# A change to a kernel

A Trainium2 kernel in raw Bass. Each change is traced through the code before it is run; then its result is given, and at the end why.

## The inputs

From the reference program:

~~~python
D_MODEL = 1024
BATCH = 1
SEQ = 256
DEPTH = 2
MEM_LEN = 256
GROUP_WIDTH = D_MODEL // 2
D_MIX = 3 * GROUP_WIDTH
MOBA_HEAD_DIM = 64
MOBA_HEADS = GROUP_WIDTH // MOBA_HEAD_DIM
MOBA_BLOCK = 256
MOBA_TOPK = 3
MOBA_Q_CHUNK = 16
HGRN_HEAD_DIM = 128
HGRN_HEADS = GROUP_WIDTH // HGRN_HEAD_DIM
HGRN_CHUNK = 64
MEM_HEAD_DIM = 128
MEM_HEADS = GROUP_WIDTH // MEM_HEAD_DIM
ROPE_THETA = 500000.0
ROPE_DIM = MOBA_HEAD_DIM // 4
NORM_EPS = 1e-6
IN_COLS = 3 * GROUP_WIDTH + 3 * GROUP_WIDTH + GROUP_WIDTH + D_MIX
CHUNK = 64
RMS_EPS = 1e-6
DN_HEADS = 4
DN_DK = 128
DN_DV = 128
DN_CONV = 4
DN_QKV = 2 * DN_HEADS * DN_DK + DN_HEADS * DN_DV
DN_VAL = DN_HEADS * DN_DV
RET_HEADS = 4
RET_DK = 128
RET_DV = 128
RET_QK = RET_HEADS * RET_DK
RET_VAL = RET_HEADS * RET_DV
ROPE_BASE = 10000.0
GN_EPS = 1e-5
POOL_WINDOWS = (2, 4, 8, 16)
POOL_GROUPS = 4
POOL_GROUP = 128
POOL_WIDTH = POOL_GROUPS * POOL_GROUP
N_BRANCH = 3
D_FF = -(-8 * D_MODEL // (3 * 256)) * 256
def setup_inputs(seed=0):
    out = dict(first_inputs(seed))
    for name, value in second_inputs(seed + 1).items():
        if name != "x":
            out[name + "_2"] = value
    return out
def setup_inputs(seed=0):
    import zlib
    import numpy as np
    out = dict(_drawn_inputs(seed))
    spreads = {}
    factors = {'moba_q_norm': 8.0,
     'moba_k_norm': 8.0,
     'hgrn_o_norm': 3.495,
     'mem_norm_g': 8.0,
     'mem_q_norm': 8.0,
     'mem_k_norm': 8.0,
     'hgrn_lb_logits': 3.122,
     'dn_out_norm_2': 3.759,
     'ret_out_norm_2': 3.28}
    for name, (base, spread) in spreads.items():
        noise = np.random.default_rng([zlib.crc32(name.encode()), seed]).standard_normal(out[name].shape)
        drawn = base * np.exp(spread * noise) if base else spread * noise
        out[name] = __import__('jax').numpy.asarray(drawn.astype(out[name].dtype))
    for name, factor in factors.items():
        out[name] = (out[name] * factor).astype(out[name].dtype)
    return out
~~~

## The kernel

This version passes the check below. Parts that the changes do not touch are left out, as marked.

~~~python
import numpy as np
import concourse.bass as bass
from concourse import mybir
from contextlib import ExitStack
P = 128
S = 256
TT = S // P
D = 1024
KD = D // P
DEPTH = 2
G = D // 2
MEM = 256
# ... lines 13 to 20 left out
SLOTS = 4
# ... lines 22 to 109 left out
STEPS = PRE + [f"A{l}.{s}" for l in range(DEPTH) for s in ORDER_1] + [f"B{l}.{s}" for l in range(DEPTH) for s in ORDER_2]
STEP_NO = {s: n for n, s in enumerate(STEPS)}
# ... lines 112 to 127 left out
    for g, (_, k) in enumerate(GROUPS):
# ... lines 129 to 135 left out
UNITS = weight_units()
# ... lines 137 to 144 left out
PART_K = 2
# ... lines 146 to 148 left out
def parts_until(u):
    return sum(1 for v, _, _ in PARTS if v <= u)
# ... lines 151 to 155 left out
    return max(u for u, (g, _, _) in enumerate(UNITS) if g == GROUP_NO[group])
def first_unit(group):
    return min(u for u, (g, _, _) in enumerate(UNITS) if g == GROUP_NO[group])
def mixer_program(nc, w, out):
    F = mybir.dt.float32
# ... lines 161 to 165 left out
    with ctx:
        def sb(name, shape, dt=F):
            return ctx.enter_context(nc.sbuf_tensor(name, shape, dt))
        def sem(name):
            return ctx.enter_context(nc.semaphore(name))
# ... lines 171 to 184 left out
        small = sb("small", [P, 512])
# ... lines 186 to 204 left out
        def region(at, *shape):
            n = int(np.prod(shape))
            assert at + n <= ARENA
            v = arena[:, at:at + n]
            if len(shape) == 1:
                return v
            names = "abcd"[:len(shape)]
            return v.rearrange(f"p ({' '.join(names)}) -> p {' '.join(names)}",
                               **{c: s for c, s in zip(names[:-1], shape[:-1])})
        R1 = {g: 1024 * n for n, g in enumerate(["QH", "FH", "IH", "QA", "KA", "VA", "QM", "Z0", "Z1", "Z2", "KM", "VM"])}
# ... lines 215 to 222 left out
        a_QT, a_KT, a_S, a_PT, a_o, a_hi = take(2048), take(1024), take(3072), take(3072), take(1024), take(2048)
        assert at <= ARENA, at
        mem_hat = region(a_memh, TT, KD, P)
        mem_s = region(a_memT, TT, KD, P)
# ... lines 227 to 267 left out
        g_mp, g_fp = region(b_e + 2048, D), region(b_gf, D)
# ... lines 269 to 271 left out
            v = early_turns[:, (n - 1) * P:n * P] if n < 3 else late_turns[:, (n - 3) * P:(n - 2) * P]
            return v[:, None, :].to_broadcast([P, NH, P])
        xs2 = region(b_e, TT, D)
        sq2 = region(b_e, 2048)
        sg = region(b_tmp, 2, 2, S)
# ... lines 277 to 282 stand in the diff
        mix_hT_hi = part("mix_hT_hi", b_tmp, TT, KD, P)
        mix_hT_rest = nc.alloc_sbuf_tensor_at("mix_hT_rest", [P, TT, KD, P], FR, offset=hT_byte)
        first_hi = [part("first_hi0", a_hi, UNIT_K, F32_COLS),
                    nc.alloc_sbuf_tensor_at("first_hi1", [P, UNIT_K, F32_COLS], FR, offset=const_byte + 4 * CONST_AT["cos"][0])]
        assert CONST_AT["ret_decay"][0] - CONST_AT["cos"][0] == UNIT_K * F32_COLS
        out_hi = [part(f"out_hi{i}", at_, UNIT_K, F32_COLS) for i, at_ in enumerate((a_qs, a_km))]
        mem_hi, mem_rest = part("mem_hi", a_PT, TT, KD, P), part("mem_rest", a_memT, TT, KD, P)
        first_hT_hi = part("first_hT_hi", R1["QH"], TT, KD, P)
        final_hi = part("final_hi", R1["QH"], UNIT_K, F32_COLS)
        first_hT_rest = nc.alloc_sbuf_tensor_at("first_hT_rest", [P, TT, KD, P], FR, offset=hT_byte)
        gated_hi = [part(f"gated_hi{j}", R1[g], TT, 4, P) for j, g in enumerate(("QA", "VM", "QM"))]
        gated_rest = [part(f"gated_rest{j}", R1[f"Z{j}"], TT, 4, P) for j in range(3)]
        hT_hi, hT_rest = part("hT_hi", R2["V"], TT, KD, P), part("hT_rest", R2["RQ"], TT, KD, P)
        hid_hi, hid_rest = part("hid_hi", R2["RV"], FF_G, 2, S), part("hid_rest", R2["RV"] + FF_G * 2 * S, FF_G, 2, S)
        assert R2["RV"] + 2 * FF_G * 2 * S <= b_x + 2048 and b_kt + 2048 <= b_qd
        mres = region(R2["Q"], TT, D)
        po_hi, po_rest = part("po_hi", R2["K"], 4, S), part("po_rest", R2["PU"], 4, S)
        ret_hi, ret_rest = part("ret_hi", R2["RV"], TT, 4, P), part("ret_rest", R2["RQ"], TT, 4, P)
        dn_hi, dn_rest = part("dn_hi", R2["RG"], TT, 4, P), part("dn_rest", R2["Q"], TT, 4, P)
        sum_hi = [part(f"sum_hi{j}", R2[f"G{4 + j}"], TT, 4, P) for j in range(2)]
        sum_rest = [part(f"sum_rest{j}", R2[f"G{2 + j}"], TT, 4, P) for j in range(2)]
        def reg(blk, g):
            return region((R1 if blk == "A" else R2)[g], TT, F32_COLS)
        def heads(v, n=NH):
            return v.rearrange("p t (h d) -> p (t h) d", h=n)
        gp = ctx.enter_context(nc.psum_tensor("gp", [P, 4, F32_COLS], F))
# ... lines 309 to 314 stand in the diff
        step_read = [sem(f"step_read{i}") for i in range(4)]
        pow_asked, pow_given = sem("pow_asked"), sem("pow_given")
        v_chain, a_chain = sem("v_chain"), sem("a_chain")
        out_done = sem("out_done")
        w_rounded, w_split = sem("w_rounded"), sem("w_split")
        named = {}
        pow_widths = []
        def sig(name):
            if name not in named:
                named[name] = sem(name)
            return named[name]
        def computed(step):
            return step_done, STEP_NO[step] + 1
        def read_out(step):
            return step_read[STEP_NO[step] % 4], STEP_NO[step] // 4 + 1
        def bank(step, *dims):
            v = mp[:, STEP_NO[step] % 4]
            if len(dims) == 2:
                n = dims[0] * dims[1]
                return v[:, 0:n].rearrange("p (a b) -> p a b", a=dims[0])
            return v[:, 0:dims[0]] if dims else v
# ... lines 336 to 398 left out
        def unit_loads(u):
            g, k0, nk = UNITS[u]
            name = GROUPS[g][0]
            l, n = int(name[1]), name[3:]
            def piece(src, c0, width=F32_COLS, to=0):
                return (wt[:, u % SLOTS, 0:nk, to:to + width],
                        src[l, k0 * P:(k0 + nk) * P, c0:c0 + width].rearrange("(k p) n -> p k n", p=P))
            if name[0] == "A":
                if n in ("KM", "VM"):
                    return [piece(w["w_mem_kv"], 0 if n == "KM" else G)]
                if n[0] == "O":
                    return [piece(w["w_out"], G * int(n[1]))]
                return [piece(w["w_in"], COL_1[n])]
            if n in COL_2:
                return [piece(w["w_in_2"], COL_2[n])]
            j = int(n[-1]) if n[0] != "F" else int(n[1:])
            if n[0] == "B":
                return [piece(w[{"P": "w_branch_pool_2", "R": "w_branch_ret_2", "D": "w_branch_dn_2"}[n[1]]], G * j)]
            if n[0] == "M":
                return [piece(w["w_out_2"], G * j)]
            if n[0] == "F":
                return [piece(w["ffn_gate_2"], 256 * j, 256), piece(w["ffn_up_2"], 256 * j, 256, 256)]
            return [piece(w["ffn_down_2"], G * j)]
        slot_total = [0] * SLOTS
        unit_value = []
        for u in range(len(UNITS)):
            slot_total[u % SLOTS] += 16 * len(unit_loads(u))
            unit_value.append(slot_total[u % SLOTS])
        @block.sync
        def _(sp):
# ... lines 429 to 435 stand in the diff
                                      ("lb", "hgrn_lb_logits"), ("pool_scale", "pool_scale_2")):
                        r0, k = COL_A[name]
                        sp.dma_start(small[r0:r0 + DEPTH * k, 0:P], w[src].rearrange("l (k p) -> (l k) p", p=P)).then_inc(loaded["rows"], 16)
                    sp.dma_start(small[0:TAP_ROWS, P:2 * P], w["dn_conv_2"].rearrange("l w (k p) -> (l w k) p", p=P)).then_inc(loaded["rows_b"], 16)
                    for name, src in (("ret_g", "ret_out_norm_2"), ("do_g", "dn_out_norm_2"), ("mq_g", "mem_q_norm"), ("mk_g", "mem_k_norm"),
                                      ("ho_g", "hgrn_o_norm")):
                        r0, k = COL_B[name]
                        sp.dma_start(small[r0:r0 + DEPTH * k, P:2 * P], w[src].rearrange("l (k p) -> (l k) p", p=P)).then_inc(loaded["rows_b"], 16)
                if u == SLOTS:
                    for c0, c1 in ((P, CONST_AT["cos"][0]), (CONST_AT["ret_decay"][0], CONST_AT["inv_freq"][0])):
                        sp.dma_start(const[:, c0:c1], w["shape_constants"][:, c0:c1]).then_inc(loaded["const"], 16)
                    c0 = LATER_AT["lower"][0]
                    sp.dma_start(flips, w["shape_constants"][:, c0:c0 + 2 * P]).then_inc(loaded["flips"], 16)
                    sp.dma_start(pos[:, :], w["positions"][0].rearrange("(t p) -> p t", p=P), allow_slow_non_contiguous=True).then_inc(loaded["gain1"], 16)
                    sp.dma_start(C("inv_freq"), w["shape_constants"][:, CONST_AT["inv_freq"][0]:CONST_COLS]).then_inc(loaded["gain1"], 16)
                    for l in range(DEPTH):
                        for dst, src in ((g_qk[:, l, 0], "moba_q_norm"), (g_qk[:, l, 1], "moba_k_norm"), (a_log[:, l], "dn_A_log_2"),
                                         (dt_bias[:, l], "dn_dt_bias_2")):
                            sp.dma_start(dst, w[src][l:l + 1].to_broadcast([P, dst.shape[1]])).then_inc(loaded["gain1"], 16)
                        sp.dma_start(w_ba[:, l], w["w_in_2"][l, :, BA_COL:BA_COL + 8].rearrange("(k p) n -> p k n", p=P)).then_inc(loaded["ba"], 16)
                if u >= SLOTS:
                    sp.wait_ge(w_used, halves_until(u - SLOTS))
                if u == last_unit(f"A{DEPTH - 1}.O1") + SLOTS:
                    c0 = LATER_AT["lower"][0]
                    sp.dma_start(lower, w["shape_constants"][:, c0:c0 + P]).then_inc(loaded["lower"], 16)
                if u == last_unit(f"A{DEPTH - 1}.O1") + 2 * SLOTS + 1:
                    c0 = LATER_AT["turn"][0]
                    for dst, c1 in ((early_turns, c0), (late_turns, c0 + 2 * P)):
                        sp.dma_start(dst, w["shape_constants"][:, c1:c1 + dst.shape[1]]).then_inc(loaded["masks"], 16)
                if u == last_unit(f"A{DEPTH - 1}.O1") + 2 * SLOTS:
                    c0, c1 = CONST_AT["cos"][0], CONST_AT["ret_decay"][0]
                    sp.dma_start(const[:, c0:c1], w["shape_constants"][:, c0:c1]).then_inc(loaded["const2"], 16)
                for dst, src in unit_loads(u):
                    sp.dma_start(dst, src).then_inc(w_loaded[u % SLOTS], 16)
            for t in range(TT):
                sp.wait_ge(sig("x_tile"), 2 * (3 * DEPTH) - TT + t + 1)
                sp.dma_start(out[0, t * P:(t + 1) * P, :], x[:, t, :]).then_inc(out_done, 16)
            sp.wait_ge(out_done, 16 * TT)
        @block.tensor
        def _(pe):
            state = {"unit": 0, "step": 0}
            def begin(step, *waits):
                n = STEP_NO[step]
                assert n == state["step"], (step, STEPS[state["step"]])
                state["step"] += 1
                if n >= 4:
                    pe.wait_ge(step_read[n % 4], n // 4)
                for wait in waits:
                    pe.wait_ge(*wait)
            def end(ins):
                ins.then_inc(step_done, 1)
            def transposes(step, tiles, *waits):
                begin(step, *waits)
# ... lines 489 to 501 stand in the diff
                        for c in range(4):
                            o = group_bank(group, c // 2)[:, S * (c % 2):S * (c % 2) + S]
                            for i, (a, b) in enumerate(((hi, h_hi), (hi, h_rest), (rest, h_hi))):
                                last = nc.tensor.matmul(o, a[:, k, P * c:P * c + P], b[:, :, k0 + k, :],
                                                        start=(k0 + k == 0 and c % 2 == 0 and i == 0),
                                                        stop=(k0 + k == KD - 1 and i == 2), skip_group_check=True)
                else:
                    for t in t_range:
                        if tile_ready is not None:
                            pe.wait_ge(*tile_ready(t))
# ... lines 512 to 518 stand in the diff
            def split_units(group, count, halfway=None, tile_ready=None):
                for _ in range(count):
                    u = state["unit"]
                    g, k0, _ = UNITS[u]
                    assert GROUPS[g][0] == group
                    state["unit"] += 1
                    if k0 == k_ends(group)[0] and g >= 2:
                        pe.wait_ge(group_read[g % 2], g // 2)
                    for n in range(parts_until(u - 1), parts_until(u)):
                        if halfway is not None and n > parts_until(u - 1):
                            halfway()
                        split_part(n, range(TT), tile_ready).then_inc(w_used, 1)
            def split_tail(count, between={}, signal=True, banks_of=None):
                first = state["unit"]
                state["unit"] += count
                for t in range(TT):
                    for u in range(first, first + count):
                        g, k0, _ = UNITS[u]
# ... lines 537 to 543 left out
                        for n in range(parts_until(u - 1), parts_until(u)):
# ... lines 545 to 547 left out
                            if t == TT - 1:
                                last.then_inc(w_used, 1)
                        if t == 0 and signal and GROUPS[g][0][3:] in ("M0", "O0") and u == last_unit(GROUPS[g][0]):
                            last.then_inc(sig("first_half"), 1)
                    if t == 0 and signal:
                        last.then_inc(sig("first_tile"), 1)
            def tile_transposes(prefix, n, t):
                src, ready = (x, (sig("x_tile"), 2 * (n - 1) + t + 1)) if prefix[3:] == "fT" else (xs2, (sig("x_normed"), 2 * n + t + 1))
                for i in (2 * t, 2 * t + 1):
                    transposes(f"{prefix}{i}", [src[:, t, (4 * (i % 2) + j) * P:(4 * (i % 2) + j + 1) * P] for j in range(4)], ready)
# ... lines 558 to 560 left out
            def rows_first(prefix, n):
                tile_taken(prefix, 0)
                def banks_of(g):
                    if n == DEPTH:
                        return sig("x_tile"), 2 * (n - 1) + 1
                    return sig("tile0_read"), 2 * (n - DEPTH - 1) + 1 + g - GROUP_NO[GROUPS[UNITS[state["unit"] - SLOTS][0]][0]]
                split_tail(SLOTS, {(0, 2 if prefix[3:] == "fT" else 3): lambda: tile_transposes(prefix, n, 1), (1, 0): lambda: tile_taken(prefix, 1)},
                           signal=False, banks_of=banks_of)
            def x_transposes(names, src, n):
                for i in range(4):
# ... lines 571 to 595 stand in the diff
                split_units(s("FH"), 2)
                for t in range(TT):
                    transposes(s(f"kmT{t}"), [reg("A", "KM")[:, t, P * j:P * j + P] for j in range(4)], (sig("km_normed"), l + 1))
                for g in ("QH", "IH"):
                    split_units(s(g), 2)
# ... lines 601 to 612 left out
                def flip_values():
                    begin(s("ihr"), (loaded["flips"], 16))
# ... lines 615 to 895 left out
            assert state["unit"] == len(UNITS) and state["step"] == len(STEPS)
        @block.scalar
        def _(act):
# ... lines 899 to 903 left out
            def move(name, func=ACT.Copy, dst=None):
                act.wait_ge(*summed(name))
                dst = reg(name[0], name[3:]) if dst is None else dst
                nc.scalar.activation(dst, group_banks(name), func).then_inc(group_read[GROUP_NO[name] % 2], 1)
            def move_memory(name):
                act.wait_ge(*summed(name))
                for t in range(TT):
                    ins = nc.scalar.activation(reg("A", name[3:])[:, t], group_bank(name, t), ACT.Copy, scale=small[:, 504 + t:505 + t])
                ins.then_inc(group_read[GROUP_NO[name] % 2], 1)
            rounded = [0]
# ... lines 914 to 920 stand in the diff
                    elif GROUPS[UNITS[u][0]][0] in SPLIT_A:
                        n = first_index(u)
                        if n in (24, 25):
                            act.wait_ge(*computed(f"A{GROUPS[UNITS[u][0]][0][1]}.hg8"))
                        elif n > 25 or (u > n and n < 2):
                            act.wait_ge(*part_used(u - 4, k))
                        elif u >= 2:
                            act.wait_ge(*part_used(u - 2, k))
                    elif i is not None and i >= MIX_HI:
                        mixer = MIX_UNITS[int(GROUPS[UNITS[u][0]][0][1])]
                        if i < 2 * MIX_HI:
                            act.wait_ge(w_used, halves_until(mixer[0] - 1))
                        else:
                            act.wait_ge(*part_used(mixer[i - 2 * MIX_HI if i < 3 * MIX_HI else i - MIX_HI], k))
                    nc.scalar.activation(rounded_part(u)[:, k:k + nk, :], wt[:, u % SLOTS, k:k + nk, :], ACT.Copy)\
                        .then_inc(w_rounded, 1)
                    rounded[0] += 1
            def x_square(n, t, junk):
                if n > 0:
# ... lines 940 to 955 stand in the diff
                    round_weights(parts_until(first_unit(s("KM")) + i))
                def evacuate(step, dst, src, scale=1.0):
                    act.wait_ge(*computed(s(step)))
                    nc.scalar.activation(dst, src, ACT.Copy, scale=scale).then_inc(step_read[STEP_NO[s(step)] % 4], 1)
                def y_rounded(j):
                    for t in range(TT):
                        act.wait_ge(*computed(s(f"yT{2 * j + t}")))
                        scale = 1.0 if j != 1 else col_b("ho_g", l)
                        nc.scalar.activation(gated_hi[j][:, t], bank(s(f"yT{2 * j + t}"), 4, P), ACT.Copy, scale=scale).then_inc(sig("y_rounded"), 1)
                def gate_sigmoid(j):
                    act.wait_ge(*taken(s(f"Z{j}")))
                    if j == 2:
                        act.wait_ge(*computed(s("ms3")))
# ... lines 969 to 982 left out
                def attn_exp(h0):
                    act.wait_ge(sig("attn_max"), 2 * l + h0 // 4 + 1)
                    for h in range(h0, h0 + 4):
                        for t in range(TT):
                            sc = sco[:, h, 0:P] if t == 0 else sco[:, h, P:3 * P]
                            nc.scalar.activation(sc, sc, ACT.Exp, bias=small[:, 368 + 8 * t + h:369 + 8 * t + h],
                                                 accum_out=small[:, 384 + 8 * t + h:385 + 8 * t + h]).then_inc(sig("attn_probs"), 1)
                def mem_exp():
                    for h in range(NH):
                        act.wait_ge(sig("mem_max"), NH * l + h + 1)
                        for t in range(TT):
                            ins = nc.scalar.activation(msc[:, h, t, :], bank(s(f"ms{h}"), TT, MEM)[:, t, :], ACT.Exp, scale=P ** -0.5,
                                                       bias=small[:, 400 + 4 * t + h:401 + 4 * t + h],
                                                       accum_out=small[:, 408 + 4 * t + h:409 + 4 * t + h])
                        ins.then_inc(step_read[STEP_NO[s(f"ms{h}")] % 4], 1)
                if l == 0:
                    act.wait_ge(loaded["x"], 16)
# ... lines 1000 to 1011 stand in the diff
                    act.wait_ge(*read_out(s(f"xT{2 * t + 1}")))
                    nc.scalar.activation(first_hT_hi[:, t], hT[:, t], ACT.Copy).then_inc(sig("first_rounded"), 1)
                act.wait_ge(sig("mem_rstd"), 1)
                move_memory(s("KM"))
                act.wait_ge(*taken(s("KM")))
                nc.scalar.activation(km_sq, heads(reg("A", "KM")), ACT.Square).then_inc(sig("km_squared"), 1)
# ... lines 1018 to 1026 left out
                move(s("FH"), dst=cum.rearrange("p (b c) s -> p b (c s)", b=2))
                round_until(7)
                round_weights(parts_until(first_unit(s("KM")) + 8) - 1)
# ... lines 1030 to 1047 left out
                for n, g in ((2, None), (3, "QM"), (4, None), (5, "QA"), (6, None), (7, "KA"), (8, None)):
# ... lines 1049 to 1054 left out
                    if n == 3:
                        act.wait_ge(*taken(s("QM")))
                        nc.scalar.activation(qm_sq, heads(reg("A", "QM")), ACT.Square).then_inc(sig("qm_squared"), 1)
                    if n == 5:
                        act.wait_ge(*taken(s("QA")))
                        nc.scalar.activation(qk_sq[:, 0:1024], reg("A", "QA").rearrange("p t c -> p (t c)"), ACT.Square).then_inc(sig("qk_sq"), 1)
                move(s("VA"))
                act.wait_ge(*taken(s("KA")))
                nc.scalar.activation(qk_sq[:, 1024:2048], reg("A", "KA").rearrange("p t c -> p (t c)"), ACT.Square).then_inc(sig("qk_sq"), 1)
# ... lines 1064 to 1071 left out
                for t in range(TT):
                    st = s(f"qaT{t}")
                    act.wait_ge(*computed(st))
                    nc.scalar.activation(QT[0:64, 0:8:2, t * P:t * P + P], bank(st, 4, P)[0:64], ACT.Copy)
                    nc.scalar.activation(QT[64:128, 1:8:2, t * P:t * P + P], bank(st, 4, P)[64:128], ACT.Copy).then_inc(step_read[STEP_NO[st] % 4], 1)
# ... lines 1077 to 1080 left out
                for t in range(TT):
                    act.wait_ge(*computed(s(f"hgo{t}")))
                    nc.scalar.activation(region(a_B, TT, G)[:, t], bank(s(f"hgo{t}")), ACT.Square).then_inc(sig("ho_squared"), 1)
# ... lines 1084 to 1097 left out
                if l + 1 < DEPTH:
                    act.wait_ge(*computed(s("oa1")))
                    for t in range(TT):
                        act.wait_ge(sig("mem_gained"), 4 + t + 1)
                        nc.scalar.activation(mem_hi[:, t], mem_s[:, t], ACT.Copy).then_inc(sig("mem_rounded"), 1)
# ... lines 1103 to 1109 left out
            def h_round(prefix, gain, t, dst):
                for i in (2 * t, 2 * t + 1):
                    st = f"{prefix}{i}"
                    act.wait_ge(*computed(st))
# ... lines 1114 to 1117 left out
            for l in range(DEPTH):
# ... lines 1119 to 1133 left out
                def result(names, n, upcoming=(), rows_out=None):
                    def square(t, j):
                        nc.scalar.activation(xs2[:, t, G * j:G * j + G], group_bank(names[j], t), ACT.Square,
                                             accum_out=small[:, 364 + 2 * j + t:365 + 2 * j + t]).then_inc(sig("res_sq"), 1)
# ... lines 1138 to 1156 left out
                def evacuate(step, dst, src, scale=1.0):
                    act.wait_ge(*computed(s(step)))
                    nc.scalar.activation(dst, src, ACT.Copy, scale=scale).then_inc(step_read[STEP_NO[s(step)] % 4], 1)
# ... lines 1160 to 1186 left out
                nc.scalar.activation(eg, bank(s("gb1"), NH, P), ACT.Exp).then_inc(step_read[STEP_NO[s("gb1")] % 4], 1)
                move(s("RV"))
                act.dma_start(pw, w["pool_w_2"][l].rearrange("g c d -> c g d")).then_inc(loaded["early"], 16)
                act.dma_start(g_fp, w["ffn_post_norm_2"][l:l + 1].to_broadcast([P, D])).then_inc(loaded["late"], 16)
                round_until(13)
                for j, g in enumerate("QKV"):
                    for t in range(TT):
                        st = s(f"bT{j}{t}")
                        act.wait_ge(*computed(st))
# ... lines 1196 to 1199 left out
                        ins.then_inc(step_read[STEP_NO[st] % 4], 1)
# ... lines 1201 to 1207 left out
                for n, g in enumerate(("DZ", "G2", "G3", "G4", "G5", "G0", None)):
# ... lines 1209 to 1228 left out
                    if n == 4:
                        for i in range(2):
                            act.wait_ge(*computed(s(f"py{i}")))
# ... lines 1232 to 1235 left out
                def round_retention(t):
                    act.wait_ge(*computed(s(f"oT_r{t}")))
# ... lines 1238 to 1241 left out
                act.dma_start(g_mp, w["mix_post_norm_2"][l:l + 1].to_broadcast([P, D])).then_inc(loaded["late"], 16)
# ... lines 1243 to 1251 left out
                for t in range(TT):
                    act.wait_ge(*computed(s(f"oT_d{t}")))
                    nc.scalar.activation(dn_hi[:, t], bank(s(f"oT_d{t}"), 4, P), ACT.Copy, scale=col_b("do_g", l)).then_inc(sig("dn_rounded"), 1)
                move(s("G1"), ACT.Sigmoid)
                round_until(36)
                def round_sum(j):
                    for t in range(TT):
                        act.wait_ge(*computed(s(f"yT{2 * j + t}")))
                        nc.scalar.activation(sum_hi[j][:, t], bank(s(f"yT{2 * j + t}"), 4, P), ACT.Copy).then_inc(sig("sum_rounded"), 1)
# ... lines 1261 to 1266 left out
                def turned(j):
                    act.wait_ge(*computed(s(f"fh{j}")))
                    nc.scalar.activation(hid_hi[:, j], bank(s(f"fh{j}"), 2, S), ACT.Copy).then_inc(sig("turned"), 1)
                for j in range(FF_G):
# ... lines 1271 to 1273 left out
                    act.wait_ge(*summed(s(f"F{j}")))
# ... lines 1275 to 1288 left out
        def _(dve):
# ... lines 1290 to 1294 left out
            def evac(ins, step):
                ins.then_inc(step_read[STEP_NO[step] % 4], 1)
                dve.wait_ge(*read_out(step))
            def mul(o, i0, i1):
                return nc.vector.tensor_tensor(o, i0, i1, ALU.mult)
# ... lines 1300 to 1303 left out
            def ask(src, n, scale, eps, at=0):
                pow_widths.append((at, n))
                nc.vector.tensor_scalar(rs_in[:, at:at + n], src, scale, eps, ALU.mult, ALU.add).then_inc(pow_asked, 1)
                return len(pow_widths), at, n
            def given(asked):
                count, at, n = asked
                dve.wait_ge(pow_given, count)
                return rs_out[:, at:at + n]
            def rstd(src, n, scale, eps):
                return given(ask(src, n, scale, eps))
            halved = [0]
            def weight_rests(count):
                while halved[0] < count:
                    u, k, nk = PARTS[halved[0]]
                    dve.wait_ge(w_rounded, halved[0] + 1)
                    sub(wt_rest[:, u % SLOTS, k:k + nk, :], wt[:, u % SLOTS, k:k + nk, :], rounded_part(u)[:, k:k + nk, :].bitcast(F))\
                        .then_inc(w_split, 1)
                    halved[0] += 1
            def over(v2, n, d):
                return v2[:, :, None].to_broadcast([P, n, d])
            def head_norm(vw, n, d, gain, scale, eps, tmp2):
                v(mul(tmp2, vw, vw))
                v(nc.vector.tensor_reduce(small[:, 420:420 + n], tmp2, X, ALU.add))
                r = rstd(small[:, 420:420 + n], n, scale, eps)
                v(mul(vw, vw, over(r, n, d)))
                if gain is not None:
                    v(mul(vw, vw, gain))
            def absolute(o, i):
# ... lines 1332 to 1356 stand in the diff
                pf, ang, turns = small[:, 288:290], small[:, 304:320].rearrange("p (t j) -> p t j", t=2), small[:, 352:360]
                an = small[:, 304:320]
                red, co, tr = small[:, 320:336], small[:, 336:352], small[:, 440:456]
                v(nc.vector.tensor_scalar(pf, pos[:, :], 1.0, None, ALU.mult))
                v(mul(ang, pf[:, :, None].to_broadcast([P, 2, ROT]), C("inv_freq")[:, None, :].to_broadcast([P, 2, ROT])))
# ... lines 1362 to 1369 left out
            def zeros():
                dve.wait_ge(sig("rot_ready"), 1)
                v(copy(rot[:, :, 2:4, :], rot[:, :, 0:2, :]))
                dve.wait_ge(loaded["const"], 16 * 2)
                dve.wait_ge(loaded["ba"], 16 * DEPTH)
                v(copy(w_ba_parts[:, :, :, 0:8], w_ba[:, :, :, :]))
                sub(w_ba_parts[:, :, :, 8:16], w_ba[:, :, :, :], w_ba_parts[:, :, :, 0:8].bitcast(F)).then_inc(sig("ba_split"), 1)
            def normed_T(step, src_gain, dst):
                dve.wait_ge(*computed(step))
                evac(mul(dst, bank(step, 4, P), src_gain[:, :, None].to_broadcast([P, 4, P])), step)
            def norm_tile(n, t, dst, meanwhile=None):
# ... lines 1381 to 1385 left out
                nc.vector.tensor_scalar(dst[:, t], x[:, t], r[:, 0:1], None, ALU.mult).then_inc(sig("x_normed"), 1)
# ... lines 1387 to 1397 left out
            def next_rows(t, n, upcoming, rows_out):
# ... lines 1399 to 1409 left out
                if late_scale and t == 1:
                    dve.wait_ge(sig("x_sq"), 2 * n + TT)
                    r = given(ask(small[:, 360:362], TT, 1.0 / D, 1e-6))
                    copy(row_scale, r).then_inc(sig("x_normed"), TT)
            def scale_memory(l):
                for t in range(TT):
                    mul(mem_s[:, t], mem_hat[:, t], col("mem_norm_g", l)[:, :, None].to_broadcast([P, KD, P])).then_inc(sig("mem_gained"), 1)
            def memory_rests():
                for t in range(TT):
                    dve.wait_ge(sig("mem_rounded"), 4 + t + 1)
                    sub(mem_rest[:, t], mem_s[:, t], mem_hi[:, t].bitcast(F)).then_inc(sig("mem_scaled"), TT)
            for l in range(DEPTH):
                s = lambda n: f"A{l}.{n}"
                def rests_until(i):
                    weight_rests(parts_until(first_unit(s("KM")) + i))
                def group_in(g):
                    n = GROUP_NO[s(g)]
                    return group_read[n % 2], n // 2 + 1
# ... lines 1428 to 1433 stand in the diff
                    evac(copy(cols[:, COL_A_ROWS:], bank("colB", COL_B_ROWS)), "colB")
                    for i in range(DEPTH):
                        ins = mul(small[:, 508 + i:509 + i], col_b("mq_g", i), col_b("mk_g", i))
                    ins.then_inc(sig("mem_gain"), 1)
                    dve.wait_ge(sig("cleared"), 1)
                rests_until(2)
                for i in range(4):
                    t, q = divmod(i, 2)
                    normed_T(s(f"xT{i}"), col("norm_g", l)[:, 4 * q:4 * q + 4], hT[:, t, 4 * q:4 * q + 4, :])
# ... lines 1443 to 1448 stand in the diff
                v(nc.vector.tensor_reduce(small[:, 420:428], km_sq, X, ALU.add))
                asked = ask(small[:, 420:428], 8, 1.0 / P, 1e-6)
                rests_until(4)
                mul(km, km, over(given(asked), 8, P)).then_inc(sig("km_normed"), 1)
# ... lines 1453 to 1530 left out
                def collect(n):
                    st = s(f"hg{n}")
                    dve.wait_ge(*computed(st))
# ... lines 1534 to 1539 left out
                def collect_tile(t):
                    dst = hst[:, 0] if t == 0 else hst[:, 1, :, ::-1]
                    v(nc.vector.copy_predicated(dst, over_heads(upper if t == 0 else first_lower), both_st))
                    st = s(f"hg0_{t}")
                    dve.wait_ge(*computed(st))
                    evac(nc.vector.copy_predicated(dst, over_heads(ident), bank(st, NH, P)), st)
                def attn_scores(h0):
                    for h in range(h0, h0 + 4):
                        dve.wait_ge(*computed(s(f"sc{h}")))
# ... lines 1549 to 1575 left out
                if l == 0:
                    dve.wait_ge(loaded["flips"], 16)
# ... lines 1578 to 1603 left out
                for h in range(NH):
                    dve.wait_ge(*computed(s(f"ms{h}")))
# ... lines 1606 to 1624 left out
                for t in range(TT):
                    st = s(f"om{t}")
                    dve.wait_ge(*computed(st))
# ... lines 1628 to 1652 left out
                for t in range(TT):
                    st = s(f"oa{t}")
                    dve.wait_ge(*computed(st))
# ... lines 1656 to 1690 left out
            for l in range(DEPTH):
# ... lines 1692 to 1695 left out
                def add_result(names, gain, n, upcoming=(), rows_out=None):
# ... lines 1697 to 1701 left out
                    def squared(count):
                        dve.wait_ge(sig("res_sq"), 4 * border + count)
# ... lines 1704 to 1740 left out
                def silu(j):
                    dve.wait_ge(sig("conv_sig"), 3 * l + j + 1)
                    src, sg3, dst = (z[:, 4 * j:4 * j + 4, :] for z in (cT3, e3, conv))
# ... lines 1744 to 1748 left out
                dve.wait_ge(*computed(s("ba")))
# ... lines 1750 to 1752 left out
                dve.wait_ge(*computed(s("bat")))
# ... lines 1754 to 1765 left out
                copy(gbc, gates[:, :, None].to_broadcast([P, 8, P])).then_inc(sig("gates_ready"), 1)
# ... lines 1767 to 1769 left out
                dve.wait_ge(*computed(s("cg")))
                v(copy(small[:, 56:64], bank(s("cg"))[:, 0:8]))
                evac(sub(small[:, 64:72], bank(s("cg"))[:, 8:16], small[:, 56:64]), s("cg"))
                dve.wait_ge(*computed(s("gb0")))
                evac(sub(decay[:, 0], bank(s("gb0"), NH, P), over(small[:, 56:60], NH, P)), s("gb0"))
                dve.wait_ge(*computed(s("gb1")))
# ... lines 1776 to 1814 left out
                dve.wait_ge(loaded["masks"], 16 * 2)
# ... lines 1816 to 1819 left out
                for t, dst in enumerate((both_m, late_m)):
                    dve.wait_ge(*computed(s(f"mm{t}")))
# ... lines 1822 to 1824 left out
                for t in range(TT):
                    dve.wait_ge(*computed(s(f"at{t}")))
# ... lines 1827 to 1831 left out
                dve.wait_ge(*computed(s("mi")))
# ... lines 1833 to 1836 left out
                for n in range(len(LEVELS)):
                    if n > 1:
                        st = s(f"T{n}")
                        dve.wait_ge(*computed(st))
                        evac(mul(left_inv, bank(st, NH, P), turn(n)), st)
                    rests_until(17 + 2 * n)
                    if n > 0:
                        st = s(f"Z{n}")
                        dve.wait_ge(*computed(st))
# ... lines 1846 to 1854 left out
                    if n == 0:
                        dve.wait_ge(loaded["const2"], 16)
# ... lines 1857 to 1873 left out
                    if n == 2:
                        for i, dst in enumerate((rst[:, 0], rst[:, 1], rst_late[:, :, :])):
                            dve.wait_ge(*computed(s(f"rs{i}")))
# ... lines 1877 to 1956 left out
                dve.wait_ge(loaded["late"], 16 * 2 * (l + 1))
# ... lines 1958 to 1987 left out
        def _(pool):
# ... lines 1989 to 2013 left out
~~~

## The check

Each version is built for the chip and then run in the instruction-level simulator with its race detector on. The run must end, and the outputs must be finite and agree with the reference within bounds. A version can fail by a data race, a semaphore race, a deadlock, NaN or inf, wrong values, a read of memory that it has not written, or a refusal by the build. The simulator fills memory that was never written with NaN and refuses most reads of bytes that still belong to an earlier tile.

## Change 1, to the kernel above

~~~diff
--- before.py
+++ after.py
@@ -277,6 +277,7 @@
         def part(name, at, *shape):
             assert at + int(np.prod(shape)) <= ARENA
             return nc.alloc_sbuf_tensor_at(name, [P, *shape], FR, offset=arena_byte + 4 * at)
+        idle_rows = part("idle_rows", a_o, F32_COLS)
         wt_rest = nc.alloc_sbuf_tensor_at("wt_rest", [P, SLOTS, UNIT_K, F32_COLS], FR, offset=wt_byte)
         wt_hi = [part(f"wt_hi{i}", [b_x + 2048, b_c + 1024, b_ml, b_kt][i], UNIT_K, F32_COLS) for i in range(SLOTS)]
         mix_hi = [part(f"mix_hi{i}", [b_rst, b_gm][i], UNIT_K, F32_COLS) for i in range(MIX_HI)]
@@ -309,6 +310,7 @@
         mp = ctx.enter_context(nc.psum_tensor("mp", [P, 4, F32_COLS], F))
         loaded = {n: sem("loaded_" + n) for n in ("ident", "const", "const2", "gain0", "rows", "rows_b", "x", "mem0", "mem1", "gain1", "early", "late", "ba", "flips", "lower", "masks")}
         w_loaded = [sem(f"w_loaded{i}") for i in range(SLOTS)]
+        first_part = sem("first_part")
         w_used = sem("w_used")
         group_read = [sem(f"group_read{i}") for i in range(2)]
         step_done = sem("step_done")
@@ -429,7 +431,10 @@
             sp.dma_start(const[:, 0:P], w["shape_constants"][:, 0:P]).then_inc(loaded["ident"], 16)
             for t in range(TT):
                 sp.dma_start(region(a_S, TT, D)[:, t], w["mem"][0, t * P:(t + 1) * P, :]).then_inc(loaded[f"mem{t}"], 16)
-            for u in range(len(UNITS)):
+            (dst, src), = unit_loads(0)
+            for k, signal in ((0, first_part), (PART_K, w_loaded[0])):
+                sp.dma_start(dst[:, k:k + PART_K], src[:, k:k + PART_K]).then_inc(signal, 16)
+            for u in range(1, len(UNITS)):
                 if u == 2:
                     sp.dma_start(x[:, :, :], w["x"][0].rearrange("(t p) d -> p t d", p=P)).then_inc(loaded["x"], 16)
                     for name, src in (("norm_g", "norm_g"), ("mix_pre", "mix_pre_norm_2"), ("ffn_pre", "ffn_pre_norm_2"),
@@ -489,13 +494,16 @@
                 for j, tile in enumerate(tiles):
                     last = nc.tensor.transpose(bank(step)[:, P * j:P * j + P], tile, ident)
                 end(last)
-            def split_part(n, t_range, tile_ready=None):
+            def split_part(n, t_range, tile_ready=None, terms=(0, 1, 2)):
                 u, k1, nk = PARTS[n]
                 g, k0, _ = UNITS[u]
                 group = GROUPS[g][0]
                 hi, rest = rounded_part(u), wt_rest[:, u % SLOTS]
                 k_first, k_last = k_ends(group)
-                pe.wait_ge(w_split, n + 1)
+                if terms == (0,):
+                    pe.wait_ge(w_rounded, n + 1)
+                else:
+                    pe.wait_ge(w_split, n + 1)
                 if group in BY_COLUMN:
                     h_hi, h_rest = columns_of(group)
                     for k in range(k1, k1 + nk):
@@ -512,7 +520,8 @@
                         for k in range(k1, k1 + nk):
                             kk = k0 + k
                             s_hi, s_rest = rows_of(group, kk, t)
-                            for i, (a, b) in enumerate(((s_hi, hi), (s_hi, rest), (s_rest, hi))):
+                            for i in terms:
+                                a, b = ((s_hi, hi), (s_hi, rest), (s_rest, hi))[i]
                                 last = nc.tensor.matmul(group_bank(group, t), a, b[:, k, :],
                                                         start=(kk == k_first and i == 0), stop=(kk == k_last and i == 2))
                 return last
@@ -571,25 +580,43 @@
                     t, q = divmod(i, 2)
                     transposes(names(i), [src[:, t, (4 * q + j) * P:(4 * q + j + 1) * P] for j in range(4)],
                                (sig("x_normed"), 2 * n + t + 1))
+            def idle_products(count):
+                for _ in range(count):
+                    nc.tensor.matmul(gp[:, 3], idle_rows[:, 0:P], idle_rows[:, :], start=True, stop=True)
+            pe.wait_ge(sig("idle_rows"), 1)
+            idle_products(4)
             pe.wait_ge(loaded["ident"], 16)
             begin("colM", (loaded["gain0"], 16))
             end(nc.tensor.transpose(bank("colM")[:, 0:16], small[0:16, 0:P], ident[0:16, 0:16]))
+            idle_products(4)
             for i in range(4):
                 t, q = divmod(i, 2)
                 transposes(f"memT{i}", [region(a_S, TT, D)[:, t, (4 * q + j) * P:(4 * q + j + 1) * P] for j in range(4)],
                            (loaded[f"mem{t}"], 16))
+            idle_products(5)
             def columns():
                 begin("colA", (loaded["rows"], 16 * 5))
                 end(nc.tensor.transpose(bank("colA")[:, 0:COL_A_ROWS], small[0:COL_A_ROWS, 0:P], ident[0:COL_A_ROWS, 0:COL_A_ROWS]))
                 begin("colB", (loaded["rows_b"], 16 * (1 + len(COL_B))))
                 end(nc.tensor.transpose(bank("colB")[:, 0:COL_B_ROWS], small[0:COL_B_ROWS, P:2 * P], ident[0:COL_B_ROWS, 0:COL_B_ROWS]))
+            def first_unit_parts():
+                state["unit"] += 1
+                pe.wait_ge(sig("mem_rounded"), 1)
+                split_part(0, (0,), terms=(0,))
+                pe.wait_ge(sig("mem_scaled"), 1)
+                split_part(0, (0,), terms=(1, 2))
+                pe.wait_ge(sig("mem_scaled"), 2)
+                split_part(0, (1,)).then_inc(w_used, 1)
+                split_part(1, range(TT)).then_inc(w_used, 1)
             for l in range(DEPTH):
                 s = lambda n: f"A{l}.{n}"
-                split_units(s("KM"), 1, tile_ready=lambda t: (sig("mem_scaled"), 4 * l + TT * (t + 1)))
                 if l == 0:
+                    first_unit_parts()
+                    split_units(s("KM"), 1, tile_ready=lambda t: (sig("mem_scaled"), TT + t + 1))
                     columns()
                     pe.wait_ge(sig("cleared"), 1)
-                split_units(s("KM"), 1)
+                else:
+                    split_units(s("KM"), 2, tile_ready=lambda t: (sig("mem_scaled"), 4 * l + TT * (t + 1)))
                 x_transposes(lambda i: s(f"xT{i}"), xs, l)
                 split_units(s("VM"), 2)
                 pe.wait_ge(sig("first_split"), TT * (l + 1))
@@ -914,7 +941,7 @@
             def round_weights(count):
                 while rounded[0] < count:
                     u, k, nk = PARTS[rounded[0]]
-                    act.wait_ge(w_loaded[u % SLOTS], unit_value[u])
+                    act.wait_ge(*((first_part, 16) if (u, k) == (0, 0) else (w_loaded[u % SLOTS], unit_value[u])))
                     i = mixer_index(u)
                     if u == last_unit(f"A{DEPTH - 1}.O1"):
                         act.wait_ge(*summed(f"A{DEPTH - 1}.Z0"))
@@ -940,16 +967,21 @@
                     act.wait_ge(sig("x_tile"), 2 * (n - 1) + t + 1)
                 nc.scalar.activation(junk, x[:, t, :], ACT.Square, accum_out=small[:, 360 + t:361 + t]).then_inc(sig("x_sq"), 1)
             act.dma_start(small[0:16, 0:P], w["mem_norm_g"].rearrange("l (k p) -> (l k) p", p=P)).then_inc(loaded["gain0"], 16)
+            def round_memory(t, q):
+                act.wait_ge(sig("mem_gained"), 2 * t + q + 1)
+                nc.scalar.activation(mem_hi[:, t, 4 * q:4 * q + 4, :], mem_s[:, t, 4 * q:4 * q + 4, :], ACT.Copy).then_inc(sig("mem_rounded"), 1)
+            round_memory(0, 0)
+            round_weights(1)
+            round_memory(1, 0)
+            round_weights(2)
+            round_memory(0, 1)
+            round_weights(3)
+            round_memory(1, 1)
+            round_weights(4)
             for i in range(4):
                 t, q = divmod(i, 2)
-                act.wait_ge(sig("mem_gained"), i + 1)
-                if i == 3:
-                    round_weights(1)
-                nc.scalar.activation(mem_hi[:, t, 4 * q:4 * q + 4, :], mem_s[:, t, 4 * q:4 * q + 4, :], ACT.Copy).then_inc(sig("mem_rounded"), 1)
-            round_weights(parts_until(1))
-            for t in range(TT):
-                ins = nc.scalar.activation(region(R1["Z0"], TT, D)[:, t], region(a_S, TT, D)[:, t], ACT.Square, accum_out=small[:, 364 + t:365 + t])
-            ins.then_inc(sig("mem_squared"), 1)
+                nc.scalar.activation(mem_hat[:, t, 4 * q:4 * q + 4, :], bank(f"memT{i}", 4, P), ACT.Copy)\
+                    .then_inc(step_read[STEP_NO[f"memT{i}"] % 4], 1)
             for l in range(DEPTH):
                 s = lambda n: f"A{l}.{n}"
                 def round_until(i):
@@ -1000,12 +1032,12 @@
                 for t in range(TT):
                     x_square(l, t, sq[:, t * D:(t + 1) * D])
                 if l == 0:
-                    for i in range(4):
-                        t, q = divmod(i, 2)
-                        nc.scalar.activation(mem_hat[:, t, 4 * q:4 * q + 4, :], bank(f"memT{i}", 4, P), ACT.Copy)\
-                            .then_inc(step_read[STEP_NO[f"memT{i}"] % 4], 1)
                     act.wait_ge(sig("cleared"), 1)
                 round_until(2)
+                if l == 0:
+                    for t in range(TT):
+                        ins = nc.scalar.activation(region(R1["Z0"], TT, D)[:, t], region(a_S, TT, D)[:, t], ACT.Square, accum_out=small[:, 364 + t:365 + t])
+                    ins.then_inc(sig("mem_squared"), 1)
                 round_until(3)
                 for t in range(TT):
                     act.wait_ge(*read_out(s(f"xT{2 * t}")))
@@ -1332,25 +1364,29 @@
                 return nc.vector.scalar_tensor_tensor(o, i, -1.0, i, ALU.mult, ALU.max)
             def copy(o, i):
                 return nc.vector.tensor_copy(o, i)
+            nc.vector.memset(idle_rows[:, :], 0.0).then_inc(sig("idle_rows"), 1)
             v(nc.vector.memset(minus_half[:, :], -0.5))
             dve.wait_ge(*computed("colM"))
             evac(copy(cols[:, 0:16], bank("colM", 16)), "colM")
-            for i in range(4):
-                t, q = divmod(i, 2)
-                dve.wait_ge(*computed(f"memT{i}"))
-                mul(mem_s[:, t, 4 * q:4 * q + 4, :], bank(f"memT{i}", 4, P),
+            def gain_memory(t, q):
+                dve.wait_ge(*computed(f"memT{2 * t + q}"))
+                mul(mem_s[:, t, 4 * q:4 * q + 4, :], bank(f"memT{2 * t + q}", 4, P),
                     col("mem_norm_g", 0)[:, 4 * q:4 * q + 4][:, :, None].to_broadcast([P, 4, P])).then_inc(sig("mem_gained"), 1)
-            for i in range(4):
-                t, q = divmod(i, 2)
-                if i == 2:
-                    weight_rests(1)
-                dve.wait_ge(sig("mem_rounded"), i + 1)
+            def rest_of_memory(t, q):
+                dve.wait_ge(sig("mem_rounded"), 2 * q + t + 1)
                 sub(mem_rest[:, t, 4 * q:4 * q + 4, :], mem_s[:, t, 4 * q:4 * q + 4, :], mem_hi[:, t, 4 * q:4 * q + 4, :].bitcast(F))\
                     .then_inc(sig("mem_scaled"), 1)
-            weight_rests(parts_until(1))
-            dve.wait_ge(sig("mem_squared"), 1)
-            r = rstd(small[:, 364:366], 2, 1.0 / D, 1e-6)
-            copy(small[:, 504:506], r).then_inc(sig("mem_rstd"), 1)
+            gain_memory(0, 0)
+            gain_memory(0, 1)
+            rest_of_memory(0, 0)
+            gain_memory(1, 0)
+            weight_rests(1)
+            rest_of_memory(1, 0)
+            weight_rests(2)
+            gain_memory(1, 1)
+            rest_of_memory(0, 1)
+            rest_of_memory(1, 1)
+            weight_rests(4)
             def rotation_angles():
                 dve.wait_ge(loaded["ident"], 16)
                 dve.wait_ge(loaded["gain1"], 16 * (2 + 4 * DEPTH))
@@ -1428,6 +1464,7 @@
                 if l == 0:
                     for t in range(TT):
                         norm_tile(0, t, xs)
+                    weight_rests(5)
                     dve.wait_ge(*computed("colA"))
                     evac(copy(cols[:, 16:COL_A_ROWS], bank("colA", COL_A_ROWS)[:, 16:COL_A_ROWS]), "colA")
                     dve.wait_ge(*computed("colB"))
@@ -1443,6 +1480,10 @@
                 for t in range(TT):
                     dve.wait_ge(sig("first_rounded"), TT * l + t + 1)
                     sub(first_hT_rest[:, t], hT[:, t], first_hT_hi[:, t].bitcast(F)).then_inc(sig("first_split"), 1)
+                if l == 0:
+                    dve.wait_ge(sig("mem_squared"), 1)
+                    r = rstd(small[:, 364:366], 2, 1.0 / D, 1e-6)
+                    copy(small[:, 504:506], r).then_inc(sig("mem_rstd"), 1)
                 rests_until(3)
                 dve.wait_ge(sig("km_squared"), l + 1)
                 km = heads(reg("A", "KM"))
~~~

### Trace

1. Diff inventory.
   - `idle_rows`: FR tile, 512 words at `a_o`.
   - `first_part`: new semaphore. Unit 0 is loaded by two DMAs.
   - `split_part`: gains `terms` and a `w_rounded` wait.
   - PE prologue: idle products into `gp[:, 3]`, then `first_unit_parts`. Layer 1 issues both KM units together.
   - ACT: part (0,0) waits `first_part`; memory rounding reordered; `mem_hat` copies moved earlier; memory squares moved later.
   - DVE: memset; gains, rests and weight rests interleaved; `weight_rests(5)` added; `mem_rstd` moved after `first_split`.

2. Does `idle_rows` overlap live data? The `take` order is `a_S` 3072, `a_PT` 3072, `a_o` 1024, `a_hi` 2048. `mem_hi` uses 2*8*128 = 2048 words of `a_PT`, and `first_hi0` starts at `a_hi`. The 512 words fit inside `a_o`. DVE's memset covers all 512 before `pe.wait_ge(sig("idle_rows"), 1)` passes, so nothing unwritten is read. An early writer of `a_o` does not appear in the printed lines; the definitions of `sq` and `xs` are left out.

3. Idle product legality: lhsT is [128,128], rhs is [128,512], and the output is 512 fp32, one bank. Operands are SBUF and the result is PSUM. Group 0 (KM) must use a different pair from group 1 (`g % 2`); the `group_bank` body is left out. Even a shared bank would be harmless: all 13 products are issued before the first KM product, the Trainium skill's PSUM page says matmuls complete in program order, and KM's own `start` overwrites. No early ACT or DVE access to `gp` is printed. The memset writes FR like the other parts' producers, with value 0.

4. Unit 0 load. `unit_loads(0)` has one piece, so `unit_value[0]` = 16. The DMA of k 0:2 gives `first_part` 16, and that of k 2:4 gives `w_loaded[0]` 16. PARTS[0] = (0,0,2) waits `first_part`; (0,2,2) waits `w_loaded[0]` ≥ 16. Two in-flight DMAs do not share a semaphore. Unit 4 reuses slot 0 after `w_used` ≥ 2 and brings `w_loaded[0]` to 32, matching the total. The loop from 1 still meets `u == 2` and `u == SLOTS`.

5. Memory counters. DVE gains in order (0,0),(0,1),(1,0),(1,1): `mem_gained` 1,2,3,4. ACT waits `2*t+q+1`: (0,0)→1, (1,0)→3, (0,1)→2, (1,1)→4; each names its own gain. ACT increments `mem_rounded` in order (0,0),(1,0),(0,1),(1,1). DVE waits `2*q+t+1`: 1,2,3,4 in the same order. `mem_scaled` counts likewise: 1=(0,0), 2=(1,0), 3=(0,1), 4=(1,1).

6. Can this interleaving lock up? DVE: gain, gain, rest(0,0) needs rounded 1; ACT gives it after gain 1. DVE then gains (1,0) and waits `w_rounded` 1, which ACT's `round_weights(1)` gives. rest(1,0) needs rounded 2; ACT needed gained 3, already given. `weight_rests(2)` follows `round_weights(2)`. ACT's round (0,1) needs 2, and round (1,1) needs 4; DVE gains (1,1) after two weight rests. `weight_rests(4)` follows `round_weights(4)`. No cycle. `memT3`, if it is step 4, waits for the colM evacuation, which DVE does first.

7. `first_unit_parts`. The first call reads tile 0, kk 0 and 1, term 0: `mem_hi` quarter (0,0) and the rounded weight. `mem_rounded` ≥ 1 and `w_rounded` ≥ 1 cover both. DVE may meanwhile write `wt_rest` in place, but term 0 does not read it. Terms 1 and 2 wait `w_split` 1 and `mem_scaled` 1. `start` fires only at kk 0, i 0, and the rest accumulates. Tile 1 waits `mem_scaled` 2. Part 1 (k 2,3) is in the same q = 0 quarters and waits `w_split` 2. Two `w_used` increments match two parts.

8. Unit 1 covers k 4..7. The waits are TT+t+1: tile 0→3=(0,1), tile 1→4=(1,1). Correct. Layer 1: `memory_rests` adds TT per tile, giving 6 and 8, and the waits are 4+2 and 4+4. Both units take them.

9. Overwrites in place. `mem_rest` lies on `mem_s`. DVE's rest waits for ACT's rounding of that quarter, which is the other reader. ACT's rounding of unit 2 into `first_hi` waits `part_used(0, k)`. Unit 0's count for k 0 is attached to the last tile 1 product, so earlier reads of part 0 are complete; DVE's read of that part completed before `w_split` 1.

10. Removed waits around the memT banks. Can ACT's `mem_hat` copy collide with DVE's gain read? The PSUM page says ACT and DVE reads of one bank also collide. ACT has passed `mem_gained` ≥ 4 in `round_memory(1, 1)`, so all four DVE reads are complete. The single `step_read` increment by ACT therefore also covers DVE. colA and colB wait on these copies, which no longer stand behind `loaded["x"]`.

11. `weight_rests(5)` waits `w_rounded` 5, the first part of unit 2. ACT reaches it in `round_until(2)` after x_square and `cleared`, needing `w_used` 1, which PE gives before `columns()`. Only a dependence of `cleared` on DVE's later column evacuations could close a cycle; the Pool lines that would signal `cleared` are left out, and nothing printed shows such a dependence. PE passes `columns()` without DVE beyond banks already freed.

12. `mem_squared` moved. ACT order: `cleared`, `round_until(2)`, squares, `round_until(3)`, `first_rounded`. `round_until(3)` needs unit 1's `w_used`, which comes after `mem_scaled` 4 and `w_split` 4. DVE waits `first_rounded`, then `mem_squared`, then asks for the power; ACT waits `mem_rstd` only afterwards. KM's move reads `small[:, 504:506]` after it. The request index comes from `len(pow_widths)`, so asking after the x norms renumbers consistently; the Pool loop over it is left out.

13. Does the later square read or write stale bytes? It reads raw memory at `a_S` and writes junk over Z0 and Z1. DVE previously waited `mem_squared` before `norm_tile`, so `xs` now needs to be disjoint from Z0/Z1 and `a_S`, and `sq` from `a_S`. Their definitions are left out. Printed users show no overlap: `first_hT_hi` is at QH, `mem_hat` at `a_memh`, `mem_hi` at `a_PT`. `mem_hat` at its own `take` slot does not touch `a_S` by the printed names.

14. rs buffers: the memory request follows both x tiles' `x_normed` operations on DVE's in-order queue, and its `given` precedes the copy. The km request comes after the copy and a chained reduce. Accumulator columns 364:366 are outside the row loads in columns 0:256.

15. Weighing. All printed counters match, and no certain fault was found. The riskiest access is PE's term 0 read before the rests exist, closed by `pe.wait_ge(w_rounded, n + 1)` together with `mem_rounded` ≥ 1. What remains is unseen placement of `sq`/`xs` and the Pool order around `cleared`: a possible race or deadlock, shown by no line. The version is expected to pass.

Verdict before the run: it passes the check (chance of passing: 80 in 100).

### Result

The version was refused by the build.

~~~text
AssertionError: memset: ap has dtype dt.float32r, which MEMSET cannot write (the compiler back end fails NEFF generation with NCC_IXCG864, an ISA check); memset a float32 bitcast of the access pattern instead, ap.bitcast(dt.float32), which fills it with the constant's float32 bits (a float32r matmul truncates the low 12 mantissa bits of whatever the tile holds)
  line 2053, in kernel: mixer_program(nc, w, out)
  line 1320, in mixer_program: @block.vector
  line 1367, in _: nc.vector.memset(idle_rows[:, :], 0.0).then_inc(sig("idle_rows"), 1)
~~~

## Why change 1 failed

Another version passed the same check. Against the failing version:

~~~diff
--- before.py
+++ after.py
@@ -970,11 +970,17 @@
             def round_memory(t, q):
                 act.wait_ge(sig("mem_gained"), 2 * t + q + 1)
                 nc.scalar.activation(mem_hi[:, t, 4 * q:4 * q + 4, :], mem_s[:, t, 4 * q:4 * q + 4, :], ACT.Copy).then_inc(sig("mem_rounded"), 1)
+            def square_memory(t):
+                act.wait_ge(loaded[f"mem{t}"], 16)
+                nc.scalar.activation(region(R1["Z0"], TT, D)[:, t], region(a_S, TT, D)[:, t], ACT.Square, accum_out=small[:, 364 + t:365 + t])\
+                    .then_inc(sig("mem_squared"), 1)
+            square_memory(0)
             round_memory(0, 0)
             round_weights(1)
             round_memory(1, 0)
             round_weights(2)
             round_memory(0, 1)
+            square_memory(1)
             round_weights(3)
             round_memory(1, 1)
             round_weights(4)
@@ -1034,10 +1040,6 @@
                 if l == 0:
                     act.wait_ge(sig("cleared"), 1)
                 round_until(2)
-                if l == 0:
-                    for t in range(TT):
-                        ins = nc.scalar.activation(region(R1["Z0"], TT, D)[:, t], region(a_S, TT, D)[:, t], ACT.Square, accum_out=small[:, 364 + t:365 + t])
-                    ins.then_inc(sig("mem_squared"), 1)
                 round_until(3)
                 for t in range(TT):
                     act.wait_ge(*read_out(s(f"xT{2 * t}")))
@@ -1364,7 +1366,7 @@
                 return nc.vector.scalar_tensor_tensor(o, i, -1.0, i, ALU.mult, ALU.max)
             def copy(o, i):
                 return nc.vector.tensor_copy(o, i)
-            nc.vector.memset(idle_rows[:, :], 0.0).then_inc(sig("idle_rows"), 1)
+            nc.vector.memset(idle_rows[:, :].bitcast(F), 0.0).then_inc(sig("idle_rows"), 1)
             v(nc.vector.memset(minus_half[:, :], -0.5))
             dve.wait_ge(*computed("colM"))
             evac(copy(cols[:, 0:16], bank("colM", 16)), "colM")
@@ -1385,8 +1387,10 @@
             weight_rests(2)
             gain_memory(1, 1)
             rest_of_memory(0, 1)
+            weight_rests(3)
             rest_of_memory(1, 1)
             weight_rests(4)
+            dve.wait_ge(sig("mem_squared"), TT)
             def rotation_angles():
                 dve.wait_ge(loaded["ident"], 16)
                 dve.wait_ge(loaded["gain1"], 16 * (2 + 4 * DEPTH))
@@ -1481,7 +1485,6 @@
                     dve.wait_ge(sig("first_rounded"), TT * l + t + 1)
                     sub(first_hT_rest[:, t], hT[:, t], first_hT_hi[:, t].bitcast(F)).then_inc(sig("first_split"), 1)
                 if l == 0:
-                    dve.wait_ge(sig("mem_squared"), 1)
                     r = rstd(small[:, 364:366], 2, 1.0 / D, 1e-6)
                     copy(small[:, 504:506], r).then_inc(sig("mem_rstd"), 1)
                 rests_until(3)
~~~

The message names `nc.vector.memset(idle_rows[:, :], 0.0)`. The change creates this operand with `idle_rows = part("idle_rows", a_o, F32_COLS)`, and `part` allocates every tile as `FR`, which the message reports as `dt.float32r`. The DVE block passes that access pattern to `memset` without a cast. The assertion fires while the block is being traced, so no wait, slot or PSUM bank plays a part.

The deciding rule comes from the message: MEMSET cannot write float32r. Other instructions do write `FR` tiles in this code, such as the ACT copy into `mem_hi` and the `sub` into `mem_rest`. The rule is therefore about MEMSET and not about float32r outputs in general.

The repair is `nc.vector.memset(idle_rows[:, :].bitcast(F), 0.0)`. It fills the same 512 words per partition through a float32 view, while the matmuls still read the tile as `FR`. This cures the refusal. The passing version also moves the memory squares and DVE's wait on `mem_squared` earlier and adds `weight_rests(3)`, so its run does not show that the cast alone would pass the whole check. The constant is 0.0, so the truncation of the low 12 mantissa bits that the message mentions loses nothing.

On a chip. The build refuses this version, so no program exists and nothing reaches a chip.

The trace in hindsight. Step 3 went wrong. It tested the idle matmul for shape, memory and bank, then said "The memset writes FR like the other parts' producers, with value 0". That took the legality of one opcode from others. The printed producers of `FR` parts are `nc.scalar.activation` copies and `sub`, and no printed line of the kernel runs a memset on a `part` tile.

Two prints showed that the case was new. `part` returns `FR`, and DVE casts such tiles with `.bitcast(F)` when it reads them, as in `mem_hi[:, t, 4 * q:4 * q + 4, :].bitcast(F)`. The new memset was the only MEMSET shown on an `FR` tile, so its operand dtype needed its own check.

Step 15 repeated the gap: it weighed counters, placement and `cleared`, and left out the new instruction's operand type. It named the term 0 read as the riskiest access. The build stopped before any of the counts in steps 4 to 8 could matter.

To carry over. When a change adds a memset on a tile allocated as float32r, check the dtype of the access pattern against what MEMSET itself may write. An activation or subtraction that writes such tiles does not show that MEMSET may.
